# A change to a kernel

A Trainium2 kernel in Tile. Each change is traced through the code before it is run; then its result is given, and at the end why.

## The inputs

From the reference program:

~~~python
D_MODEL = 1024
BATCH = 1
SEQ = 256
DEPTH = 1
HEAD_DIM = 64
SB_HEADS = 8
MB_HEADS = 8
SB_WIDTH = SB_HEADS * HEAD_DIM
MB_WIDTH = MB_HEADS * HEAD_DIM
SB_QBLOCK = 128
MB_BLOCK = 256
MB_TOPK = 3
MB_QCHUNK = 64
REL_BUCKETS = 32
REL_MAX_DIST = 128
IN_WIDTH = 3 * SB_WIDTH + 3 * MB_WIDTH + 2 * D_MODEL
N_EXPERTS = 64
N_GROUPS = 8
TOPK_GROUPS = 4
TOPK_EXPERTS = 8
EXPERT_FF = 256
SHARED_FF = 256
ROUTED_SCALE = 2.5
MOE_ROW_BLOCK = 256
N_MOD = 6
EPS = 1e-6
NEG = -1e30
D_CONV = D_MODEL
CONV_WIDTH = 3
MLA_HEADS = 8
QK_NOPE = 128
QK_ROPE = 64
V_HEAD = 128
Q_LORA = 256
KV_LORA = 128
ROPE_THETA = 10000.0
Q_BLOCK = 128
MEM_LEN = 256
MEM_HEADS = 4
MEM_HEAD_DIM = D_MODEL // MEM_HEADS
N_EXPERTS_2 = 16
EXPERT_FF_2 = 1024
CAPACITY_FACTOR = 2
IN_COLS = 3 * D_CONV + Q_LORA + KV_LORA + QK_ROPE + 2 * D_MODEL
_drawn_inputs = setup_inputs
def setup_inputs(seed=0):
    out = dict(first_inputs(seed))
    for name, value in second_inputs(seed + 1).items():
        if name != "x":
            out[name + "_2"] = value
    return out
def setup_inputs(seed=0):
    import zlib
    import numpy as np
    out = dict(_drawn_inputs(seed))
    spreads = {}
    factors = {'norm_mix_g_2': 2.917,
     'conv_b_2': 4.249,
     'q_norm_g_2': 8.0,
     'kv_norm_g_2': 8.0,
     'b_gate_2': 8.0,
     'norm_mem_g_2': 8.0,
     'norm_memkv_g_2': 8.0,
     'norm_moe_g_2': 10.209,
     'norm_final_g_2': 8.031}
    for name, (base, spread) in spreads.items():
        noise = np.random.default_rng([zlib.crc32(name.encode()), seed]).standard_normal(out[name].shape)
        drawn = base * np.exp(spread * noise) if base else spread * noise
        out[name] = __import__('jax').numpy.asarray(drawn.astype(out[name].dtype))
    for name, factor in factors.items():
        out[name] = (out[name] * factor).astype(out[name].dtype)
    return out
~~~

## The kernel

This version passes the check below. Parts that the changes do not touch are left out, as marked.

~~~python
import math
from collections import deque
from contextlib import ExitStack, nullcontext
import numpy as np
import concourse.bass as bass
import concourse.tile as tile
from concourse import mybir
from concourse.masks import make_identity
F32 = mybir.dt.float32
F32R = mybir.dt.float32r
BF16 = mybir.dt.bfloat16
I32 = mybir.dt.int32
AF = mybir.ActivationFunctionType
ALU = mybir.AluOpType
AX = mybir.AxisListType.X
PSUM = bass.MemoryType.PSUM
DRAM = bass.MemoryType.DRAM
P = 128
T = 256
D = 1024
KD = D // P
# ... lines 22 to 38 stand in the diff
            out.append(g)
    return out
GROUP_PAIRS = _group_pairs()
TAP = None
def tap(nc, name, ap):
    if TAP is not None and name in TAP:
        nc.sync.dma_start(TAP[name], ap)
def body(tc, I, out):
    nc = tc.nc
    ctx = ExitStack()
    const = ctx.enter_context(tc.tile_pool(name="const", bufs=1))
    dram = ctx.enter_context(tc.tile_pool(name="dram", bufs=1, space=DRAM))
# ... lines 51 to 54 left out
    def bank(tag="d"):
        return banks["pool"].tile([P, 512], F32, name="ps_" + tag, tag=tag, bufs=banks["bufs"][tag])
    def big(slot, shape, dt, name):
        return const.tile(shape, dt, name=name, tag=f"m{slot}")
# ... lines 59 to 65 left out
    lanes = deque()
    def ring_tile():
        w = big(lanes[0], [P, 2048], F32, "w")
        lanes.rotate(-1)
        return w
    def add_lanes(*ids):
        lanes.extend(ids)
    def drop_lanes(*ids):
        for i in ids:
            lanes.remove(i)
    def load(src):
        w = ring_tile()
        w = w[:, :src.shape[-1]]
        nc.sync.dma_start(w, src)
        return w
    def cload(name, shape, dt=F32, eng=None):
        t = const.tile(shape, dt, name="c_" + name)
        (eng or nc.scalar).dma_start(t, I[name])
        return t
    vec = cload("vec", list(I["vec"].shape), eng=nc.sync)
    xT = big(0, [P, KD, T], F32, "xT")
    def col(name, n):
        o = VEC[name]
        return vec[:, o:o + n]
    ident = const.tile([P, P], F32, name="ident")
    make_identity(nc, ident)
# ... lines 92 to 96 left out
    nc.vector.tensor_add(ident2, ident[:, :64], ident[:, 64:])
    ident32 = const.tile([P, 32], F32, name="ident32")
    nc.vector.tensor_add(ident32, ident2[:, :32], ident2[:, 32:])
    iota = col("iota", P)
    iotac = col("iotac", 1)
    slotc = lambda n: col("iotac" if n == 1 else f"slot{n}", 1)
    own = lambda n: col(f"own{n}", 2 * n)
    before = const.tile([P, T], BF16, name="before")
    nc.gpsimd.memset(before, 1.0)
    nc.gpsimd.affine_select(out=before, in_=before, pattern=[[1, T]], base=0, channel_multiplier=-1,
                            compare_op=ALU.is_gt, fill=0.0)
    after = const.tile([64, 64], F32, name="after")
    nc.gpsimd.memset(after, 1.0)
    nc.gpsimd.affine_select(out=after, in_=after, pattern=[[-1, 64]], base=0, channel_multiplier=1,
                            compare_op=ALU.is_gt, fill=0.0)
# ... lines 112 to 114 left out
    def squares(pool, acc, src, ks, scale=None, eng=None):
        for k in ks:
            sq = acc if k == 0 else pool.tile([P, T], F32, name="sq", tag="t1", bufs=5)
            last = nc.scalar.activation(sq, src[:, k], AF.Square, scale=1.0 if scale is None else scale[:, k:k + 1])
            if k:
                (eng or nc.gpsimd).tensor_add(acc, acc, sq)
        return last
    def token_sums(acc):
        ps = bank("t")
# ... lines 124 to 126 left out
    def rsqrt_of(pool, ms, width, after=None):
# ... lines 128 to 138 left out
        nc.scalar.activation(y, y, AF.Exp, scale=-0.5)
# ... lines 140 to 146 left out
        ps = bank(tag)
# ... lines 148 to 151 left out
    def order(late, early):
        tc.add_manual_dep(late.ins, early.ins.name,
# ... lines 154 to 167 left out
    def split(src, hi, lo, eng=nc.vector):
# ... lines 169 to 195 left out
        def chunk(self, w, nk, ncols, eng=nc.vector):
# ... lines 197 to 226 left out
    mem_k = big(1, [P, KD, T], F32, "mem_k")
# ... lines 228 to 237 left out
    def ada(ps, u, first, last, pair):
        for half in range(2):
            w = load(I["w_ada"][2 * pair + half]).rearrange("p (k n) -> p k n", k=4)
            for j in range(4):
                mm = nc.tensor.matmul(ps[32 * j:32 * j + 32], scz[:, 4 * half + j, 31 - u:63 - u], w[:, j],
# ... lines 243 to 254 left out
    hm = big(2, [P, KD, T], F32, "hm")
# ... lines 256 to 270 left out
    rmc = const.tile([P, 2], F32, name="rmc")
# ... lines 272 to 296 left out
    for i in range(4):
        mm = ada(ps_a, i, i == 0, i == 3, i)
# ... lines 299 to 305 left out
    bias = big(11, [P, 8, 256], F32, "bias")
    for i in range(4):
        ps = bank("t")
# ... lines 309 to 323 left out
    caprow = const.tile([1, 64], F32, name="caprow")
    nc.gpsimd.dma_start(caprow, I["caprow"])
    qk = {}
    for nm, slot in (("sb", 3), ("mb", 4)):
# ... lines 328 to 375 left out
    def scores(lhs, rhs, n, i0, l0, nl, r0, nr, stop=True):
# ... lines 377 to 383 left out
    def softplus(ps, nq, name):
# ... lines 385 to 387 left out
        nc.scalar.activation(t, t, AF.Exp, scale=-1.0)
        nc.scalar.activation(t, t, AF.Ln, bias=1.0)
        sp = (keep() if nq == P else spl()).rearrange("p (h q) -> p h q", q=nq)
        nc.vector.scalar_tensor_tensor(sp.rearrange("p h q -> p (h q)"), f, 0.0, t, op0=ALU.max, op1=ALU.add)
        nc.gpsimd.affine_select(out=sp, in_=sp, pattern=[[0, 512 // nq], [1, nq]], base=0, channel_multiplier=-1,
                                compare_op=ALU.is_gt, fill=0.0)
        return sp
    def stick(ps, nq):
        a = (keep() if nq == P else aTs()).rearrange("p (h q) -> p h q", q=nq)
        nc.scalar.activation(a, ps, AF.Exp)
        nc.gpsimd.affine_select(out=a, in_=a, pattern=[[0, 512 // nq], [1, nq]], base=0, channel_multiplier=-1,
                                compare_op=ALU.is_gt, fill=0.0)
        return a
    def av(nm, v, j, a0, a1):
        ps = bank("t").rearrange("p (a t) -> p a t", a=2)
# ... lines 403 to 429 left out
    def mb_p(n, i0, qb):
        nk = P * (qb + 1)
        pss = scores(qk["q_mb"], qk["k_mb"], n, i0, qb * P, P, 0, nk)
        ps_ = []
        for r in range(2):
            s = pa.tile([P, n, nk], F32, name="mb_s", tag="t512", bufs=3)
            nc.vector.tensor_add(s, pss[r], bias[:, 2 * i0 + r:2 * (i0 + n - 1) + r + 1:2, T - nk:])
            m = pa.tile([P, n], F32, name="mb_m", tag="mbm", bufs=4)
            nc.vector.reduce_max(m, s, axis=AX)
            nc.vector.tensor_scalar(m, m, -1.0, 0.0, op0=ALU.mult, op1=ALU.add)
            l = pa.tile([P, n], F32, name="mb_l", tag="mbl", bufs=4)
            for i in range(n):
                nc.scalar.activation(s[:, i], s[:, i], AF.Exp, bias=m[:, i:i + 1], accum_out=l[:, i:i + 1])
            nc.vector.reciprocal(l, l)
            p = (keep() if nk == P else spl()).rearrange("p (h q) -> p h q", h=n)
            for i in range(n):
                nc.gpsimd.tensor_scalar(p[:, i], s[:, i], l[:, i:i + 1], 0.0, op0=ALU.mult, op1=ALU.add)
            ps_.append(p)
# ... lines 448 to 450 left out
    for j in range(2):
        p1 = mb_p(2, 2 * j, 1)
        a0 = []
        for r in range(2):
            ps = bank("t").rearrange("p (h q) -> p h q", h=2)
            for i in range(2):
                nc.tensor.transpose(ps[:, i, :P], p0[r][:, 2 * j + i], ident)
                nc.tensor.transpose(ps[:, i, P:], p1[r][:, i, :P], ident)
            a = aTs().rearrange("p (h q) -> p h q", h=2)
            nc.vector.tensor_copy(a, ps)
            a0.append(a)
        ps = bank("t").rearrange("p (h q) -> p h q", h=4)
        for r in range(2):
            for i in range(2):
                nc.tensor.transpose(ps[:, 2 * r + i], p1[r][:, i, P:], ident)
# ... lines 466 to 472 stand in the diff
        g_chunk(sg_sb[:, 2 * c:2 * c + 2], c, raw=True)
        more_ada()
    nc.scalar.activation(sg_sb, sg_sb, AF.Sigmoid)
    ada_cols(ps_a2, 4, 8)
    A2 = const.tile([P, KD], F32, name="A2")
    nc.vector.scalar_tensor_tensor(A2, mod[:, 4], 1.0, col("norm2_g", KD), op0=ALU.add, op1=ALU.mult)
    B2 = mod[:, 3]
    ps = bank("t")
# ... lines 481 to 494 left out
    for c in range(2):
        gts = []
        for u in range(2):
            gts.append(gmb().rearrange("p (a t) -> p a t", a=2))
# ... lines 499 to 505 left out
    b2row = big(6, [P, D], F32, "b2row")
    for q in range(2):
        ps = bank("t")
        for k in range(4):
            nc.tensor.matmul(ps[:, k * P:(k + 1) * P], B2[:, 4 * q + k:4 * q + k + 1].to_broadcast([P, P]), ident,
                             start=True, stop=True)
        nc.vector.tensor_copy(b2row[:, q * 512:(q + 1) * 512], ps)
    hx = big(7, [P, KD, T + 1], F32, "hx")
    nc.vector.tensor_copy(hx[:, :, T], B2)
    h2 = hx[:, :, :T]
    acc = pa.tile([P, T], F32, name="acc", tag="acc", bufs=2)
    ps_lg = bank("s")
    for c in range(4):
        def ev_x(j, ps):
            for a in range(2):
                k = 2 * c + a
                nc.vector.scalar_tensor_tensor(xT[:, k], ps[:, a], mod[:, 2, k:k + 1], xT[:, k],
                                               op0=ALU.mult, op1=ALU.add)
        SP.feat(I["w_out"][c], m_hi, m_lo, 256, KD, ev_x)
        squares(pa, acc, xT, (2 * c, 2 * c + 1), eng=nc.vector if c == 3 else nc.gpsimd)
        for k in (2 * c, 2 * c + 1):
            r = 64 * (k % 2)
            nc.tensor.matmul(ps_lg[r:r + 64, :T], wra[:, k], xT[:, k], start=(k < 2), stop=(k >= KD - 2),
# ... lines 529 to 538 stand in the diff
    lgT = pa.tile([P, T], F32, name="lgT")
    nc.vector.tensor_copy(lgT, ps_lg[:, :T])
    ps = bank("t").rearrange("p (b e) -> p b e", b=2)
    score = const.tile([P, 2, 64], F32, name="score")
    for b in range(2):
        nc.tensor.matmul(ps[:, b, :64], lgT[:, b * P:(b + 1) * P], ident2, start=True, stop=True)
        nc.vector.scalar_tensor_tensor(score[:, b], ps[:, b, :64], r2[:, b:b + 1], b0, op0=ALU.mult, op1=ALU.add)
    r2row = rows(const.tile([P, T], F32, name="r2row"), r2)
    b1.close()
    b2 = ExitStack()
    open_banks(b2, "b2", d=1, t=2, g=1, u=1, y=2, c=1)
# ... lines 550 to 562 stand in the diff
    for b in range(2):
        for q in range(2):
            s = slice(q * 512, (q + 1) * 512)
            t = pe.tile([P, 512], F32, name="htt", tag="yy")
            nc.scalar.activation(t, raws[2 * b + q], AF.Copy, scale=r2c[:, b:b + 1])
# ... lines 568 to 589 left out
    nc.vector.tensor_scalar(gn, gm, 1.0, -NEG, op0=ALU.subtract, op1=ALU.mult)
# ... lines 591 to 603 left out
    nc.vector.tensor_copy(selb, sel)
    cc = pm.tile([64, 1], F32, name="cc")
    ps = bank("t").rearrange("p (u e) -> p u e", u=2)
    for b in range(2):
# ... lines 608 to 616 stand in the diff
    nc.vector.tensor_scalar(same, crow, cc, 0.0, op0=ALU.is_equal, op1=ALU.add)
    nc.vector.tensor_mul(same, same, after)
    nc.vector.tensor_add(gtr, gtr, same)
    pos = pm.tile([64, 1], F32, name="pos")
    nc.vector.reduce_sum(pos, gtr, axis=AX)
    perm = pm.tile([64, 64], F32, name="perm")
    nc.vector.tensor_scalar(perm, iota[:64, :64], pos, 0.0, op0=ALU.is_equal, op1=ALU.add)
    permb = pm.tile([64, 64], BF16, name="permb")
    nc.vector.tensor_copy(permb, perm)
    ec = pm.tile([64, 2, 32], F32, name="ec")
    nc.vector.tensor_copy(ec[:, 0], iotac[:64].to_broadcast([64, 32]))
    nc.vector.tensor_copy(ec[:, 1], cc.to_broadcast([64, 32]))
    ps = bank("t").rearrange("p (u n) -> p u n", u=2)
    for u in range(2):
        idx_pe = nc.tensor.matmul(ps[:32, u, :64], ec[:, u], perm, start=True, stop=True)
# ... lines 632 to 637 left out
    ws = pm.tile([P, 2], F32, name="ws")
    nc.vector.reduce_sum(ws, wt, axis=AX)
    nc.vector.reciprocal(ws, ws)
    for b in range(2):
        nc.vector.tensor_scalar(wt[:, b], wt[:, b], ws[:, b:b + 1], 2.5, op0=ALU.mult, op1=ALU.mult)
    ps = bank("t")
    nc.tensor.matmul(ps[:64, :T], selb[:, 0], before, start=True, stop=False)
    nc.tensor.matmul(ps[:64, P:T], selb[:, 1], before[:, :P], start=False, stop=True)
    ps2 = bank("t").rearrange("p (u t) -> p u t", u=2)
# ... lines 647 to 652 stand in the diff
    rkT = pm.tile([64, T], F32, name="rkT")
    nc.vector.scalar_tensor_tensor(rkT, ps[:64, :T], 1.0, selT, op0=ALU.add, op1=ALU.mult)
    nc.vector.tensor_scalar(rkT, rkT, 1.0, 0.0, op0=ALU.subtract, op1=ALU.add)
    rkTb = pm.tile([64, T], BF16, name="rkTb")
    nc.vector.tensor_copy(rkTb, rkT)
    over = pm.tile([1, 64], F32, name="over")
    nc.vector.tensor_tensor(over, cso, caprow, op=ALU.is_gt)
    flag = pm.tile([1, 1], F32, name="flag")
    nc.vector.reduce_max(flag, over, axis=AX)
    flagi = pm.tile([1, 1], I32, name="flagi")
    nc.vector.tensor_copy(flagi, flag)
# ... lines 664 to 732 stand in the diff
        src = tensor[bass.ds(reg, 1)] if half is None else tensor[bass.ds(reg, 1), half]
        issued.append(nc.sync.dma_start(w, src.rearrange("e p n -> p (e n)")).ins)
# ... lines 735 to 741 stand in the diff
            cap = P // n
            for b in range(2):
                g_dve[:] = [nc.vector.tensor_tensor(
                    G[:, b, g].rearrange("p (e s) -> p e s", e=n),
                    iota[:, None, :cap].to_broadcast([P, n, cap]),
                    rkS[:, b, i0:i0 + n, None].to_broadcast([P, n, cap]), op=ALU.is_equal)]
        return G
    def expert_pair(groups, G):
        xg = big(xgs[0], [P, KD, 2 * P], F32, "xg")
        xgs.rotate(1)
# ... lines 752 to 759 left out
            nc.scalar.copy(xg[:, 2 * q:2 * q + 2], ps)
        for g, (i0, n) in enumerate(groups):
            expert_group(i0, n, G[:, :, g], xg[:, :, g * P:(g + 1) * P])
    def expert_group(i0, n, G, xg):
# ... lines 764 to 770 stand in the diff
        ps = bank("t")
        for j in range(n):
            c = permb[:, i0 + j:i0 + j + 1]
            nc.tensor.matmul(ps[cap * j:cap * (j + 1), :T],
# ... lines 775 to 777 left out
        nc.vector.tensor_scalar(S, ps[:, :T], slotc(n), 0.0, op0=ALU.is_equal, op1=ALU.add)
        ps = bank("t")
        for b in range(2):
            nc.tensor.matmul(ps[:, :2 * n], G[:, b], wS[:, b, i0:i0 + n].rearrange("p e u -> p (e u)"),
                             start=(b == 0), stop=(b == 1))
        wsl = pe.tile([P, 1], F32, name="wsl", tag="wsl")
        if n > 1:
            wm = pe.tile([P, 2 * n], F32, name="wm", tag="wm")
            nc.vector.tensor_mul(wm, ps[:, :2 * n], own(n))
            nc.vector.reduce_sum(wsl, wm, axis=AX)
        else:
# ... lines 789 to 803 stand in the diff
        nc.vector.scalar_tensor_tensor(act, pg[:, 256:], wsl, sl, op0=ALU.mult, op1=ALU.mult)
        pt = bank("t")
        for f in range(2):
# ... lines 807 to 813 stand in the diff
        for h in range(2):
            py = bank("y")
            for f in range(2):
                for j in range(n):
                    nc.tensor.matmul(py[cap * j:cap * (j + 1)], aT[:, f, cap * j:cap * (j + 1)],
                                     wd[j][:, f, h * 512:(h + 1) * 512], start=(f == 0), stop=(f == 1), **tp(j))
            split(py, yh[:, h * 512:(h + 1) * 512], yl[:, h * 512:(h + 1) * 512])
        for q in range(KD // 2):
# ... lines 822 to 826 left out
            if i0 == GROUP_PAIRS[0][0][0]:
                nc.vector.tensor_copy(y1[:, 2 * q:2 * q + 2], ps)
            else:
                nc.vector.tensor_add(y1[:, 2 * q:2 * q + 2], ps, y1[:, 2 * q:2 * q + 2])
    G = slots(GROUP_PAIRS[0])
# ... lines 832 to 859 stand in the diff
        h2 = big(xgs[0], [P, KD, T], F32, "h2")
        for k in range(KD):
            nc.vector.scalar_tensor_tensor(h2[:, k], xT[:, k], A2[:, k:k + 1], r2row, op0=ALU.mult, op1=ALU.mult)
            nc.scalar.activation(h2[:, k], h2[:, k], AF.Identity, bias=B2[:, k:k + 1])
        with tc.For_i(0, 64, 1) as e:
            wc = pe.tile([P, 2], F32, name="wc", tag="wsl2")
            nc.sync.dma_start(wc, wov_d[bass.ds(e, 1)].rearrange("e (b p) -> p (e b)", p=P))
            ws = [eload(I["w_gu"], e, half).rearrange("p (k n) -> p k n", k=4) for half in range(2)]
            wd = eload(I["w_down_e"], e, None).rearrange("p (f n) -> p f n", f=2)
            aT = pe.tile([P, 2, T], F32, name="aTf", tag="yy")
            for b in range(2):
                pg = bank("u")
                for k in range(KD):
                    nc.tensor.matmul(pg, h2[:, k, b * P:(b + 1) * P], ws[k // 4][:, k % 4],
                                     start=(k == 0), stop=(k == KD - 1))
                sl = pe.tile([P, 256], F32, name="slf", tag="sl")
                nc.scalar.activation(sl, pg[:, :256], AF.Silu)
                act = pe.tile([P, 256], F32, name="actf", tag="act")
                nc.vector.scalar_tensor_tensor(act, pg[:, 256:], wc[:, b:b + 1], sl, op0=ALU.mult, op1=ALU.mult)
                pt = bank("t").rearrange("p (f s) -> p f s", f=2)
                for f in range(2):
                    nc.tensor.transpose(pt[:, f, :P], act[:, f * P:(f + 1) * P], ident)
                nc.vector.tensor_copy(aT[:, :, b * P:(b + 1) * P], pt[:, :, :P])
            for q in range(KD // 2):
                ps = bank("c").rearrange("p (a t) -> p a t", a=2)
                for a in range(2):
                    k = 2 * q + a
                    for f in range(2):
                        nc.tensor.matmul(ps[:, a], wd[:, f, k * P:(k + 1) * P], aT[:, f], start=(f == 0),
                                         stop=(f == 1))
                nc.vector.tensor_add(y1[:, 2 * q:2 * q + 2], ps, y1[:, 2 * q:2 * q + 2])
    del issued[:]
    for gp in GROUP_PAIRS[FB:]:
        expert_pair(gp, slots(gp))
    tap(nc, "y1", y1)
# ... lines 895 to 901 stand in the diff
    nc.gpsimd.dma_start(cos2, I["cos"])
    sin2 = pb.tile([P, T], F32, name="sin2")
    nc.gpsimd.dma_start(sin2, I["sin"])
    fg = col("final_g", KD)
    fgm = pb.tile([P, KD], F32, name="fgm")
    nc.vector.tensor_mul(fgm, fg, col("norm_mix_g", KD))
    h_hi = big(8, [P, KD, T], F32R, "h_hi")
    h_lo = big(9, [P, KD, T], F32R, "h_lo")
    def scaled_split(k, g):
        nc.scalar.activation(h_hi[:, k], xT[:, k], AF.Copy, scale=g[:, k:k + 1])
        nc.vector.scalar_tensor_tensor(h_lo[:, k], xT[:, k], g[:, k:k + 1], h_hi.bitcast(F32)[:, k],
                                       op0=ALU.mult, op1=ALU.subtract)
    for k in range(KD):
        nc.vector.scalar_tensor_tensor(xT[:, k], y1[:, k], mod[:, 5, k:k + 1], xT[:, k], op0=ALU.mult, op1=ALU.add)
        scaled_split(k, fgm)
    acc, acc2 = [pb.tile([P, T], F32, name="acc", tag="acc", bufs=2) for _ in range(2)]
    squares(pb, acc, xT, range(KD))
    last = squares(pb, acc2, xT, range(KD), scale=fg, eng=nc.vector)
    r1 = rsqrt_of(pb, token_sums(acc), D, last)
    m2 = pb.tile([P, 2], F32, name="m2")
    nc.vector.tensor_mul(m2, r1, r1)
    nc.vector.tensor_mul(m2, m2, token_sums(acc2))
    r12 = rsqrt_of(pb, m2, D)
# ... lines 925 to 953 left out
    def conv():
        for c in range(4):
# ... lines 956 to 959 left out
            def ev_v(j, ps):
# ... lines 961 to 963 left out
                for a in range(2):
                    k = 2 * c + a
                    cw = lambda u: col("conv_w", 24)[:, 8 * u + k:8 * u + k + 1]
                    y = yc[:, a]
                    nc.scalar.activation(y, vp[:, a, 1:T + 1], AF.Identity, scale=cw(1),
                                         bias=col("conv_b", KD)[:, k:k + 1])
                    nc.vector.scalar_tensor_tensor(y, vp[:, a, 0:T], cw(0), y, op0=ALU.mult, op1=ALU.add)
                    nc.vector.scalar_tensor_tensor(y, vp[:, a, 2:T + 2], cw(2), y, op0=ALU.mult, op1=ALU.add)
# ... lines 972 to 977 left out
            yield
            SP.feat(I["w_in2"][8 + c], h_hi, h_lo, 256, KD, ev_v)
            yield
            SP.feat(I["w_in2"][4 + c], h_hi, h_lo, 256, KD, ev_gb)
            yield
    cv = conv()
    for _ in range(2):
        next(cv)
    def low_norm(src, g, nk, width, into):
        r = rstd_of(pb, src, nk, width)
        for k in range(nk):
            hk = pb.tile([P, T], F32, name="hk", tag="t1", bufs=5)
            nc.vector.scalar_tensor_tensor(hk, src[:, k], g[:, k:k + 1], r, op0=ALU.mult, op1=ALU.mult)
# ... lines 991 to 993 left out
    cq_hi, cq_lo = low_norm(cq, col("q_norm_g", 2), 2, 256, (low[:, 0:2], low[:, 2:4]))
    ck_hi, ck_lo = low_norm(ckv, col("kv_norm_g", 1), 1, 128, (low[:, 4:5], low[:, 5:6]))
    next(cv)
# ... lines 997 to 999 left out
    v_ml = big(13, [P, 2, D], F32, "v_ml")
# ... lines 1001 to 1003 left out
    wk = load(I["w_ukv"])
# ... lines 1005 to 1010 left out
    def softmax(pool, ps, scale):
        m = pool.tile([P, 2], F32, name="sm_m", tag="smm", bufs=4)
        nc.vector.reduce_max(m, ps, axis=AX)
        nc.vector.tensor_scalar(m, m, -scale, 0.0, op0=ALU.mult, op1=ALU.add)
        l = pool.tile([P, 2], F32, name="sm_l", tag="sml", bufs=4)
        p = tsm().rearrange("p (b n) -> p b n", b=2)
        for b in range(2):
            nc.scalar.activation(p[:, b], ps[:, b], AF.Exp, bias=m[:, b:b + 1], scale=scale,
                                 accum_out=l[:, b:b + 1])
        nc.vector.reciprocal(l, l)
        for b in range(2):
            nc.gpsimd.tensor_scalar(p[:, b], p[:, b], l[:, b:b + 1], 0.0, op0=ALU.mult, op1=ALU.add)
        return p
    def flipped(p):
        pt = bank("t").rearrange("p (c q) -> p c q", c=2)
        for c in range(2):
            for b in range(2):
                nc.tensor.transpose(pt[:, c, b * P:(b + 1) * P], p[:, b, c * P:(c + 1) * P], ident)
# ... lines 1029 to 1031 left out
    for h in range(8):
        ps = bank("s").rearrange("p (b n) -> p b n", b=2)
# ... lines 1034 to 1038 left out
        next(cv, None)
# ... lines 1040 to 1044 left out
    for _ in cv:
        pass
    r1r = rows(pb.tile([P, T], F32, name="r1r"), r1)
    for k in range(KD):
        nc.vector.scalar_tensor_tensor(xT[:, k], xT[:, k], fg[:, k:k + 1], r1r, op0=ALU.mult, op1=ALU.mult)
    tap(nc, "xmid", xT)
# ... lines 1051 to 1056 stand in the diff
        def ev_sg(dst, c0):
            def f(j, ps):
                nc.vector.tensor_mul(dst, ps, rb)
                for a in range(2):
                    nc.scalar.activation(dst[:, a], dst[:, a], AF.Sigmoid,
                                         bias=col("b_gate", 16)[:, c0 + a:c0 + a + 1])
# ... lines 1063 to 1073 left out
    add_lanes(7, 20)
# ... lines 1075 to 1077 left out
    for c in range(4):
        def ev(j, ps):
            nc.vector.tensor_add(xT[:, 2 * c:2 * c + 2], ps, xT[:, 2 * c:2 * c + 2])
            for k in (2 * c, 2 * c + 1):
                scaled_split(k, col("norm_mem_g", KD))
# ... lines 1083 to 1085 left out
    add_lanes(11, 12)
    rm = rsqrt_of(pb, token_sums(acc), D, last)
# ... lines 1088 to 1091 left out
    def mem_scores(h):
        ps = bank("s").rearrange("p (b n) -> p b n", b=2)
        for b in range(2):
            for u in range(2):
                nc.tensor.matmul(ps[:, b], qm[:, 2 * h + u, b * P:(b + 1) * P], mem_k[:, 2 * h + u],
                                 start=(u == 0), stop=(u == 1))
        return softmax(pb, ps, 1.0 / 16.0)
    def mem_out(h, p):
        a = flipped(p)
        po = bank("t").rearrange("p (u q) -> p u q", u=2)
        for u in range(2):
            for c in range(2):
                nc.tensor.matmul(po[:, u], mem_v[:, c, (2 * h + u) * P:(2 * h + u + 1) * P], a[:, c],
# ... lines 1105 to 1123 left out
    for c in range(4):
# ... lines 1125 to 1127 left out
        squares(pb, acc, xT, (2 * c, 2 * c + 1), eng=nc.vector if c == 3 else nc.gpsimd)
        for k in (2 * c, 2 * c + 1):
            nc.scalar.activation(h3[:, k], xT[:, k], AF.Copy, scale=col("norm_moe_g", KD)[:, k:k + 1])
# ... lines 1131 to 1135 left out
    nc.vector.tensor_copy(r3, rsqrt_of(pb, token_sums(acc), D))
# ... lines 1137 to 1140 left out
    ps = bank("t").rearrange("p (b e) -> p b e", b=2)
# ... lines 1142 to 1148 left out
    pm = b4.enter_context(tc.tile_pool(name="pm2", bufs=1))
# ... lines 1150 to 1152 left out
    nc.vector.reduce_max(mx, lg2, axis=AX)
# ... lines 1154 to 1161 left out
    ps = bank("t")
# ... lines 1163 to 1185 left out
    ps = bank("t").rearrange("p (b e) -> p b e", b=2)
# ... lines 1187 to 1190 left out
    G = big(15, [P, 2, E2, C2E], F32R, "G2")
# ... lines 1192 to 1198 left out
    ps = bank("t").rearrange("p (q n) -> p q n", q=4)
# ... lines 1200 to 1207 left out
    nc.vector.reduce_sum(wqs, wq, axis=AX)
    ps = bank("t").rearrange("p (e q) -> p e q", e=4)
# ... lines 1210 to 1229 left out
        ps = bank("g")
# ... lines 1231 to 1237 left out
        ps = bank("t")
# ... lines 1239 to 1259 left out
        py = bank("y")
# ... lines 1261 to 1284 left out
    r = rstd_of(pm, xT, KD, D, table=True, fast=True)
    of = big(10, [P, KD, T], F32, "of")
    for k in range(KD):
        nc.vector.scalar_tensor_tensor(of[:, k], xT[:, k], col("norm_final_g", KD)[:, k:k + 1], r,
                                       op0=ALU.mult, op1=ALU.mult)
# ... lines 1290 to 1297 left out
def _chunks(w, nk, ncols, pmajor):
    n = w.shape[1]
    w = w.reshape(P, nk, n) if pmajor else w.reshape(nk, P, n).transpose(1, 0, 2)
    return np.ascontiguousarray(
        w.reshape(P, nk, n // ncols, ncols).transpose(2, 0, 1, 3).reshape(n // ncols, P, nk * ncols))
def _t5_tables():
    dist = 255 - np.arange(384)
    n = np.maximum(dist, 0)
    nf = np.maximum(n, 1).astype(np.float32)
    large = 16 + (np.log(nf / np.float32(16)) / np.float32(math.log(8.0)) * np.float32(16)).astype(np.int32)
    b = np.where(n < 16, n, np.minimum(large, 31))
    oneh = (b[None, :] == np.arange(32)[:, None]) & (dist >= 0)[None, :]
    mask = np.where(dist >= 0, 0.0, NEG).astype(np.float32)
    return oneh.astype(np.float32), np.ascontiguousarray(np.broadcast_to(mask, (8, 384)))
def _rope_tables():
    inv = 1.0 / (np.float32(10000.0) ** (np.arange(0, 64, 2, dtype=np.float32) / np.float32(64)))
    ang = inv.astype(np.float32)[:, None] * np.arange(T, dtype=np.float32)[None]
    c, s = np.cos(ang), np.sin(ang)
    return (np.ascontiguousarray(np.concatenate([c, c, c, c]).astype(np.float32)),
            np.ascontiguousarray(np.concatenate([-s, s, -s, s]).astype(np.float32)))
def layout(inp):
    g = {k: np.asarray(v) for k, v in inp.items()}
    o = {}
    o["xT"] = np.ascontiguousarray(g["x"][0].T).reshape(P, KD, T)
    cols = []
    def addv(name, a):
        VEC[name] = sum(c.shape[1] for c in cols)
        cols.append(a)
    addv("c", g["c"][0].reshape(P, KD))
    addv("b_ada", g["b_ada"][0].reshape(6, P, KD).transpose(1, 0, 2).reshape(P, 48))
    for nm in ("norm1_g", "norm2_g"):
        addv(nm, g[nm][0].reshape(P, KD))
    addv("final_g", g["final_g"].reshape(P, KD))
    for nm in ("norm_mix_g", "norm_mem_g", "norm_memkv_g", "norm_moe_g"):
        addv(nm, g[nm + "_2"][0].reshape(P, KD))
    addv("norm_final_g", g["norm_final_g_2"].reshape(P, KD))
    addv("q_norm_g", g["q_norm_g_2"][0].reshape(2, P).T)
    addv("kv_norm_g", g["kv_norm_g_2"][0].reshape(1, P).T)
    addv("conv_w", g["conv_w_2"][0].reshape(24, P).T)
    addv("conv_b", g["conv_b_2"][0].reshape(KD, P).T)
    addv("b_gate", g["b_gate_2"][0].reshape(16, P).T)
    o["memT"] = np.ascontiguousarray(g["mem_2"][0].T).reshape(P, KD, T)
    w2 = g["w_in_2"][0]
    w2 = np.concatenate([w2[:, :3520], w2[:, 3456:3520], w2[:, 3520:]], axis=1)
# ... lines 1342 to 1349 left out
    o["w_ukv"] = np.ascontiguousarray(ukv.transpose(0, 2, 1, 3)).reshape(P, 2048)
    o["cos"], o["sin"] = _rope_tables()
    o["w_mem_q"] = _chunks(g["w_mem_q_2"][0], KD, 256, True)
    o["w_mem_kv"] = _chunks(g["w_mem_kv_2"][0], KD, 256, True)
    o["w_mem_out"] = _chunks(_perm_out(g["w_mem_out_2"][0]), KD, 256, False)
    o["w_router2"] = np.ascontiguousarray(g["w_router_2"][0].reshape(P, KD, 16))
    gu = np.stack([g["w_exp_gate_2"][0].reshape(16, P, KD, 4, 256), g["w_exp_up_2"][0].reshape(16, P, KD, 4, 256)],
                  axis=4)
    o["w_gu2"] = np.ascontiguousarray(gu.transpose(0, 2, 1, 3, 4, 5)).reshape(16, KD, P, 2048)
    o["w_down2"] = np.ascontiguousarray(
        _perm_out(g["w_exp_down_2"][0]).reshape(16, 4, 2, P, D).transpose(0, 1, 3, 2, 4)).reshape(16, 4, P, 2 * D)
    pidx = np.arange(P)
    addv("iotac", pidx[:, None].astype(np.float32))
    for n in (2, 4):
        cap = P // n
# ... lines 1365 to 1372 stand in the diff
    o["w_gu"] = np.ascontiguousarray(
        gu.reshape(N_EXP, P, 2, 4, 512).transpose(0, 2, 1, 3, 4)).reshape(N_EXP, 2, P, 2048)
    o["w_down_e"] = np.ascontiguousarray(
        _perm_out(g["w_down_e"][0]).reshape(N_EXP, 2, P, D).transpose(0, 2, 1, 3)).reshape(N_EXP, P, 2 * D)
# ... lines 1377 to 1382 stand in the diff
    o["w_ada"] = np.ascontiguousarray(wa).reshape(24, P, 2048)
    o["w_in"] = _chunks(g["w_in"][0], KD, 256, True)
    o["w_branch_sb"] = _chunks(g["w_branch_sb"][0], 4, 512, False)
    o["w_branch_mb"] = _chunks(g["w_branch_mb"][0], 4, 512, False)
    o["w_out"] = _chunks(_perm_out(g["w_out"][0]), KD, 256, False)
    oneh, dmask = _t5_tables()
    o["t5"] = np.zeros((32, 776), np.float32)
# ... lines 1390 to 1393 left out
def kernel(**inputs):
    import concourse.bacc as bacc
    from concourse.bass_utils import run_bass_kernel_spmd
    nc = bacc.Bacc("TRN2", target_bir_lowering=False, num_devices=1)
    arrays = {k: np.ascontiguousarray(v) for k, v in layout(inputs).items()}
# ... lines 1399 to 1405 left out
    return np.ascontiguousarray(y.reshape(D, T).T)[None]
~~~

## The check

Each version is built for the chip and then run in the instruction-level simulator with its race detector on. The run must end, and the outputs must be finite and agree with the reference within bounds. A version can fail by a data race, a semaphore race, a deadlock, NaN or inf, wrong values, a read of memory that it has not written, or a refusal by the build. The simulator fills memory that was never written with NaN and refuses most reads of bytes that still belong to an earlier tile. Tile gives a tile its slot at its first write; tiles of one tag take their slots in the order in which the code first writes them, while other ready work may be reordered; a deadlock over slots is found when the kernel is built.

## Change 1, to the kernel above

~~~diff
--- before.py
+++ after.py
@@ -22,17 +22,18 @@
 EPS = 1e-6
 NEG = -1e30
 FB = 9
+FILL = {1: (0,), 2: (1, 0), 4: (2,)}
 N_EXP = 64
-N1, N2 = 4, 36
+NF, N1, N2 = 2, 4, 34
 CAP1, CAP2, CAP4 = 128, 64, 32
 def _group_pairs():
-    s = [(i, 1) for i in range(N1)]
-    p = [(N1 + 2 * i, 2) for i in range(N2 // 2)]
-    q = [(N1 + N2 + 4 * i, 4) for i in range((N_EXP - N1 - N2) // 4)]
+    s = [(NF + i, 1) for i in range(N1)]
+    p = [(0, NF)] + [(NF + N1 + 2 * i, 2) for i in range(N2 // 2)]
+    q = [(NF + N1 + N2 + 4 * i, 4) for i in range((N_EXP - NF - N1 - N2) // 4)]
     out = []
     while s or p or q:
         g = []
-        for lst in (p, p) if len(out) < 4 or (len(p) > 2 and len(out) % 2) or not q else (q, s if s else p):
+        for lst in (p, p) if len(out) < 4 or not q or (len(out) % 2 and len(p) - 2 >= len(q) - len(s)) else (q, s or p):
             if lst:
                 g.append(lst.pop(0))
         if g:
@@ -466,7 +467,9 @@
         a1 = aTs().rearrange("p (h q) -> p h q", h=4)
         nc.vector.tensor_copy(a1, ps)
         av("mb", v_mb, j, a0, [a1[:, 2 * r:2 * r + 2] for r in range(2)])
-    add_lanes(10, 12, 13)
+    mem_kd = dram.tile([P, KD, T], F32, name="mem_kd")
+    nc.sync.dma_start(mem_kd, mem_k)
+    add_lanes(10, 12, 13, 1)
     gmb = quarters(11, "gmb")
     sg_sb = big(7, [P, KD, T], F32, "sg_sb")
     for c in range(4):
@@ -529,10 +532,21 @@
                              tile_position=(0, r))
             nc.scalar.activation(h2[:, k], xT[:, k], AF.Copy, scale=A2[:, k:k + 1])
     tap(nc, "x1", xT)
-    drop_lanes(10, 12, 13)
-    wv = [big(10 + c, [P, 2048], F32, "wv") for c in range(4)]
-    for c in range(4):
-        nc.sync.dma_start(wv[c], I["w_mem_kv"][4 + c])
+    drop_lanes(10)
+    wide = deque((10, 11, 16))
+    extra = deque([I["w_mem_kv"][4 + c] for c in range(4)] + [I["w_up_sh"], I["w_down_sh"]])
+    parked = deque()
+    def park(eng=nc.gpsimd):
+        if extra:
+            w = big(wide[0], [P, 2048], F32, "wx")
+            wide.rotate(-1)
+            eng.dma_start(w, extra.popleft())
+            parked.append(w)
+    for _ in range(2):
+        park(nc.sync)
+    shg = load(I["w_gate_sh"])
+    fixed = [load(I["w_gu"][e, u]) for u in range(2) for e in range(NF)] + [load(I["w_down_e"][e]) for e in range(NF)]
+    park(nc.sync)
     r2 = rsqrt_of(pa, token_sums(acc), D, sig_last[0])
     r2c = const.tile([P, 2], F32, name="r2c")
     nc.gpsimd.tensor_copy(r2c, r2)
@@ -550,13 +564,75 @@
     pm = b2.enter_context(tc.tile_pool(name="pm", bufs=1))
     pe = b2.enter_context(tc.tile_pool(name="pe", bufs=2))
     y1 = big(6, [P, KD, T], F32, "y1")
+    sgl = pm.tile([P, 2, T], F32, name="sgl")
+    sgb = pm.tile([P, 2, 2], F32, name="sgb")
+    def shared(ps, w, a):
+        w = w.rearrange("p (k n) -> p k n", k=KD)
+        for k in range(KD):
+            nc.tensor.matmul(ps[:, :T + 1], w[:, k, a * P:(a + 1) * P], hx[:, k], start=(k == 0), stop=(k == KD - 1))
+            yield
+    def shared_act(u, a, ps):
+        b = sgb[:, u, a:a + 1]
+        nc.vector.tensor_copy(b, ps[:, T:T + 1])
+        t = pe.tile([P, T], F32, name="sgt", tag="act")
+        nc.vector.tensor_mul(t, ps[:, :T], r2row)
+        if u == 0:
+            nc.scalar.activation(sgl[:, a], t, AF.Silu, bias=b)
+        else:
+            nc.vector.scalar_tensor_tensor(sgl[:, a], t, b, sgl[:, a], op0=ALU.add, op1=ALU.mult)
+    mem_v = None
+    def values():
+        nonlocal mem_v
+        mem_v = big(5, [P, 2, D], F32, "mem_v")
+        for c in range(4):
+            w = parked.popleft().rearrange("p (k n) -> p k n", k=KD)
+            for b in range(2):
+                ps = bank("d")
+                for k in range(KD):
+                    nc.tensor.matmul(ps[:, :256], hm[:, k, b * P:(b + 1) * P], w[:, k], start=(k == 0),
+                                     stop=(k == KD - 1))
+                    if k < KD - 1:
+                        yield
+                nc.scalar.activation(mem_v[:, b, 256 * c:256 * c + 256], ps[:, :256], AF.Copy, scale=rmc[:, b:b + 1])
+                if b == 0:
+                    yield
+            yield park
+    def shared_down():
+        w = parked.popleft().rearrange("p (f n) -> p f n", f=2)
+        for j in range(4):
+            ps = bank("d").rearrange("p (a t) -> p a t", a=2)
+            for a in range(2):
+                o = (2 * j + a) * P
+                for f in range(2):
+                    nc.tensor.matmul(ps[:, a], w[:, f, o:o + P], sgl[:, f], start=(f == 0), stop=(f == 1))
+                    yield
+            nc.vector.tensor_add(y1[:, 2 * j:2 * j + 2], ps, y1[:, 2 * j:2 * j + 2])
+    def pieces():
+        for a in range(2):
+            yield from shared(gate[a], shg, a)
+        yield from values()
+        w = parked.popleft()
+        for a in range(2):
+            ps = bank("d")
+            yield from shared(ps, w, a)
+            shared_act(1, a, ps)
+        yield from shared_down()
+    gate = [bank("y") for _ in range(2)]
+    todo = pieces()
+    def fill(after, n=1):
+        for _ in range(n):
+            with tc.issue_after(after.ins):
+                then = next(todo, None)
+            if then:
+                then()
     raws = []
     for b in range(2):
         for q in range(2):
             ps = bank("cdug"[2 * b + q])
             for k in range(4):
-                nc.tensor.transpose(ps[:, k * P:(k + 1) * P], h2[:, 4 * q + k, b * P:(b + 1) * P], ident)
+                raw_pe = nc.tensor.transpose(ps[:, k * P:(k + 1) * P], h2[:, 4 * q + k, b * P:(b + 1) * P], ident)
             raws.append(ps)
+    fill(raw_pe, 5)
     score_act = nc.scalar.activation(score, score, AF.Sigmoid)
     ht_hi = big(8, [P, 2, D], F32R, "ht_hi")
     ht_lo = big(9, [P, 2, D], F32R, "ht_lo")
@@ -608,9 +684,10 @@
         nc.tensor.matmul(ps[:64, 0, :64], onesb[:, :64], selb[:, b], start=(b == 0), stop=(b == 1))
     for b in range(2):
         count_pe = nc.tensor.matmul(ps[:64, 1, :1], selb[:, b], onesb[:, :1], start=(b == 0), stop=(b == 1))
-    nc.vector.tensor_copy(cc, ps[:64, 1, :1])
+    fill(count_pe, 5)
+    nc.vector.tensor_add(cc, ps[:64, 1, :1], col("first_c", 1)[:64])
     crow = pm.tile([64, 64], F32, name="crow")
-    nc.vector.tensor_copy(crow, ps[:64, 0, :64])
+    nc.vector.tensor_add(crow, ps[:64, 0, :64], col("first_r", 64)[:64])
     gtr = pm.tile([64, 64], F32, name="gtr")
     nc.vector.tensor_scalar(gtr, crow, cc, 0.0, op0=ALU.is_gt, op1=ALU.add)
     same = pm.tile([64, 64], F32, name="same")
@@ -647,6 +724,7 @@
     for b in range(2):
         nc.tensor.transpose(ps2[:64, 0, b * P:(b + 1) * P], sel[:, b], ident)
         rank_pe = nc.tensor.transpose(ps2[:64, 1, b * P:(b + 1) * P], wt[:, b], ident)
+    fill(rank_pe, 4)
     sw = pm.tile([64, 2, T], F32, name="sw")
     nc.vector.tensor_copy(sw, ps2[:64])
     selT, wT = sw[:, 0], sw[:, 1]
@@ -664,69 +742,24 @@
     ps = bank("t").rearrange("p (u b n) -> p u b n", u=2, b=2)
     for b in range(2):
         nc.tensor.matmul(ps[:, 0, b, :64], rkT[:, b * P:(b + 1) * P], perm, start=True, stop=True)
-        nc.tensor.matmul(ps[:, 1, b, :64], wT[:, b * P:(b + 1) * P], perm, start=True, stop=True)
+        last_pe = nc.tensor.matmul(ps[:, 1, b, :64], wT[:, b * P:(b + 1) * P], perm, start=True, stop=True)
+    fill(last_pe, 6)
     rkS = pm.tile([P, 2, 64], F32, name="rkS")
     nc.vector.tensor_copy(rkS, ps[:, 0, :, :64])
     wS = pm.tile([P, 2, 64, 2], F32R, name="wS")
     nc.scalar.copy(wS[:, :, :, 0], ps[:, 1, :, :64])
     nc.vector.tensor_sub(wS[:, :, :, 1], ps[:, 1, :, :64], wS.bitcast(F32)[:, :, :, 0])
     capc = pm.tile([64, 1], F32, name="capc")
-    lt = pm.tile([64, 2], F32, name="lt")
-    nc.vector.tensor_scalar(lt[:, 0:1], pos, float(N1), float(CAP1 - CAP2), op0=ALU.is_lt, op1=ALU.mult)
-    nc.vector.tensor_scalar(lt[:, 1:2], pos, float(N1 + N2), float(CAP2 - CAP4), op0=ALU.is_lt, op1=ALU.mult)
-    nc.vector.tensor_add(capc, lt[:, 0:1], lt[:, 1:2])
+    lt = pm.tile([64, 3], F32, name="lt")
+    nc.vector.tensor_scalar(lt[:, 0:1], pos, float(NF + N1), float(CAP1 - CAP2), op0=ALU.is_lt, op1=ALU.mult)
+    nc.vector.tensor_scalar(lt[:, 1:2], pos, float(NF + N1 + N2), float(CAP2 - CAP4), op0=ALU.is_lt, op1=ALU.mult)
+    nc.vector.tensor_scalar(lt[:, 2:3], pos, float(NF), float(CAP2 - CAP1), op0=ALU.is_lt, op1=ALU.mult)
+    nc.vector.reduce_sum(capc, lt, axis=AX)
     nc.vector.tensor_scalar(capc, capc, float(CAP4), 0.0, op0=ALU.add, op1=ALU.add)
     wov = pm.tile([64, T], F32, name="wov")
     nc.vector.scalar_tensor_tensor(wov, rkT, capc, wT, op0=ALU.is_ge, op1=ALU.mult)
     wov_d = dram.tile([64, T], F32, name="wov_d")
     nc.gpsimd.dma_start(wov_d, wov)
-    sgl = pm.tile([P, 2, T], F32, name="sgl")
-    sgb = pm.tile([P, 2, 2], F32, name="sgb")
-    def shared(ps, u, a):
-        w = shw[u].rearrange("p (k n) -> p k n", k=KD)
-        for k in range(KD):
-            nc.tensor.matmul(ps[:, :T + 1], w[:, k, a * P:(a + 1) * P], hx[:, k], start=(k == 0), stop=(k == KD - 1))
-            yield
-    def shared_act(u, a, ps):
-        b = sgb[:, u, a:a + 1]
-        nc.vector.tensor_copy(b, ps[:, T:T + 1])
-        t = pe.tile([P, T], F32, name="sgt", tag="act")
-        nc.vector.tensor_mul(t, ps[:, :T], r2row)
-        if u == 0:
-            nc.scalar.activation(sgl[:, a], t, AF.Silu, bias=b)
-        else:
-            nc.vector.scalar_tensor_tensor(sgl[:, a], t, b, sgl[:, a], op0=ALU.add, op1=ALU.mult)
-    shw = [load(I["w_gate_sh"])]
-    gate = [bank("y") for _ in range(2)]
-    list(shared(gate[0], 0, 0))
-    with tc.issue_after(rank_pe.ins):
-        list(shared(gate[1], 0, 1))
-    mem_v = None
-    def values():
-        nonlocal mem_v
-        mem_v = big(5, [P, 2, D], F32, "mem_v")
-        for c in range(4):
-            w = wv[c].rearrange("p (k n) -> p k n", k=KD)
-            for b in range(2):
-                ps = bank("d")
-                for k in range(KD):
-                    nc.tensor.matmul(ps[:, :256], hm[:, k, b * P:(b + 1) * P], w[:, k], start=(k == 0),
-                                     stop=(k == KD - 1))
-                    if k < KD - 1:
-                        yield
-                nc.scalar.activation(mem_v[:, b, 256 * c:256 * c + 256], ps[:, :256], AF.Copy, scale=rmc[:, b:b + 1])
-                yield
-    def shared_down():
-        w = shw[2].rearrange("p (f n) -> p f n", f=2)
-        for j in range(4):
-            ps = bank("d").rearrange("p (a t) -> p a t", a=2)
-            for a in range(2):
-                o = (2 * j + a) * P
-                for f in range(2):
-                    nc.tensor.matmul(ps[:, a], w[:, f, o:o + P], sgl[:, f], start=(f == 0), stop=(f == 1))
-                    yield
-            nc.vector.tensor_add(y1[:, 2 * j:2 * j + 2], ps, y1[:, 2 * j:2 * j + 2])
-    add_lanes(16)
     xgs, yys = deque((3, 4)), deque((14, 15))
     def eload(tensor, reg, half):
         w = ring_tile()
@@ -735,7 +768,6 @@
         return w
     issued = []
     g_dve = []
-    todo = iter(())
     def slots(groups):
         G = pe.tile([P, 2, 2, P], F32R, name="G", tag="G")
         for g, (i0, n) in enumerate(groups):
@@ -764,7 +796,7 @@
         cap = P // n
         tp = lambda j: dict(tile_position=(0, cap * j)) if n > 1 else {}
         regs, first = [], []
-        for j in range(n):
+        for j in range(n if i0 else 0):
             with tc.issue_after(issued[-8]) if len(issued) >= 8 else nullcontext():
                 regs.append(nc.sync.value_load(idx[0:1, i0 + j:i0 + j + 1], min_val=0, max_val=63))
             first.append(eload(I["w_gu"], regs[j], 0))
@@ -789,15 +821,17 @@
             nc.vector.reduce_sum(wsl, ps[:, :2], axis=AX)
         pg = bank("u")
         for half in range(2):
-            ws = [w.rearrange("p (k n) -> p k n", k=4)
-                  for w in (first if half == 0 else [eload(I["w_gu"], r, 1) for r in regs])]
+            if i0 == 0:
+                ws = fixed[NF * half:NF * half + NF]
+            else:
+                ws = first if half == 0 else [eload(I["w_gu"], r, 1) for r in regs]
+            ws = [w.rearrange("p (k n) -> p k n", k=4) for w in ws]
             for k in range(4):
                 for j in range(n):
                     mm = nc.tensor.matmul(pg[cap * j:cap * (j + 1)], xg[:, 4 * half + k, cap * j:cap * (j + 1)],
                                      ws[j][:, k], start=(half == 0 and k == 0), stop=(half == 1 and k == 3),
                                      **tp(j))
-                with tc.issue_after(mm.ins):
-                    next(todo, None)
+                fill(mm, FILL[n][k % len(FILL[n])])
         sl = pe.tile([P, 256], F32, name="sl", tag="sl")
         nc.scalar.activation(sl, pg[:, :256], AF.Silu)
         act = pe.tile([P, 256], F32, name="act", tag="act")
@@ -807,7 +841,8 @@
             nc.tensor.transpose(pt[:, f * P:(f + 1) * P], act[:, f * P:(f + 1) * P], ident)
         aT = pe.tile([P, 2, P], F32, name="aT2", tag="aT2")
         nc.scalar.copy(aT.rearrange("p f s -> p (f s)"), pt[:, :256])
-        wd = [eload(I["w_down_e"], r, None).rearrange("p (f n) -> p f n", f=2) for r in regs]
+        wd = fixed[2 * NF:] if i0 == 0 else [eload(I["w_down_e"], r, None) for r in regs]
+        wd = [w.rearrange("p (f n) -> p f n", f=2) for w in wd]
         yy = big(yys[0], [P, 2, D], F32R, "yy")
         yys.rotate(1)
         yh, yl = yy[:, 0], yy[:, 1]
@@ -832,28 +867,16 @@
     with tc.issue_after(g_dve[0].ins):
         for a in range(2):
             shared_act(0, a, gate[a])
-    free = {2: (12,), 3: (13, 2), 4: (10,), 5: (11,)}
-    def pieces():
-        yield from values()
-        for a in range(2):
-            ps = bank("d")
-            yield from shared(ps, 1, a)
-            shared_act(1, a, ps)
-        yield from shared_down()
-    todo = pieces()
-    add_lanes(4, 15)
+    free = {3: (2, 10), 4: (11, 7), 5: (16,)}
+    lanes.extendleft((15, 4))
     for i, gp in enumerate(GROUP_PAIRS[:FB]):
         expert_pair(gp, G)
         if i == 0:
             drop_lanes(4, 15)
-        if i < 2:
-            shw.append(big(10 + i, [P, 2048], F32, "shw"))
-            nc.sync.dma_start(shw[-1], I[("w_up_sh", "w_down_sh")[i]])
         add_lanes(*free.get(i, ()))
         if i + 1 < FB:
             G = slots(GROUP_PAIRS[i + 1])
-    for _ in todo:
-        pass
+    print('left', len(list(todo)))
     todo = iter(())
     fl = nc.values_load(flagi[0:1, 0:1], min_val=0, max_val=1)
     with tc.If(fl > 0):
@@ -895,7 +918,7 @@
     b2.close()
     b3 = ExitStack()
     open_banks(b3, "b3", d=2, s=3, t=3)
-    drop_lanes(2, 10, 11, 12, 13, 20)
+    drop_lanes(1, 2, 7, 10, 11, 12, 13, 20)
     SP = Split(3, 4, 14)
     pb = b3.enter_context(tc.tile_pool(name="pb", bufs=1))
     cos2 = pb.tile([P, T], F32, name="cos2")
@@ -1051,6 +1074,8 @@
     m_hi = big(11, [P, KD, T], F32R, "m_hi")
     m_lo = big(12, [P, KD, T], F32R, "m_lo")
     add_lanes(13)
+    mem_k = big(1, [P, KD, T], F32, "mem_k")
+    nc.sync.dma_start(mem_k, mem_kd)
     for c in range(4):
         s = slice(2 * c, 2 * c + 2)
         gc_, gm_ = [t512().rearrange("p (a t) -> p a t", a=2) for _ in range(2)]
@@ -1365,8 +1390,10 @@
         addv(f"slot{n}", (pidx % cap)[:, None].astype(np.float32))
         addv(f"own{n}", (pidx[:, None] // cap == np.arange(2 * n)[None] // 2).astype(np.float32))
     addv("iota", np.broadcast_to(np.arange(P, dtype=np.float32), (P, P)))
-    caps = np.where(np.arange(64) < N1, CAP1, np.where(np.arange(64) < N1 + N2, CAP2, CAP4))
-    o["caprow"] = caps.astype(np.float32)[None]
+    e = np.arange(64)
+    first = np.where(e < NF, 1000 * (NF - e), 0).astype(np.float32)
+    caps = np.where(e < NF, CAP2, np.where(e < NF + N1, CAP1, np.where(e < NF + N1 + N2, CAP2, CAP4)))
+    o["caprow"] = (first + caps).astype(np.float32)[None]
     o["w_router"] = g["w_router"][0].reshape(P, KD, N_EXP)
     o["router_bias"] = g["router_bias"]
     gu = np.concatenate([g["w_gate_e"][0], g["w_up_e"][0]], axis=-1)
@@ -1377,6 +1404,10 @@
     o["w_gate_sh"] = _chunks(g["w_gate_sh"][0], KD, 256, True)[0]
     o["w_up_sh"] = _chunks(g["w_up_sh"][0], KD, 256, True)[0]
     o["w_down_sh"] = _chunks(_perm_out(g["w_down_sh"][0]), 2, D, False)[0]
+    e = np.arange(P)
+    first = np.where(e < NF, 1000 * (NF - e), 0).astype(np.float32)
+    addv("first_c", first[:, None])
+    addv("first_r", np.broadcast_to(first[:64], (P, 64)))
     o["vec"] = np.ascontiguousarray(np.concatenate(cols, axis=1))
     wa = g["w_ada"][0].reshape(D, 6, P, KD).swapaxes(-1, -2).reshape(D, 6 * D)
     wa = wa.reshape(P, 2, 4, 12, 512).transpose(3, 1, 0, 2, 4)
~~~

### Trace

1. The diff, hunk by hunk.
 - Constants: `FILL`, `NF, N1, N2 = 2, 4, 34`, a new pairing rule.
 - After `av`: `mem_k` is copied to DRAM `mem_kd`, and slot 1 joins the lanes.
 - After `x1`: lanes 12, 13 and 1 stay. `park` cycles slots 10, 11, 16. `shg` and six `fixed` tiles come from the ring.
 - Before `raws`: `shared`, `values`, `shared_down`, `pieces` and `fill` move here. `gate` takes two "y" banks.
 - Counts: `first_c` and `first_r` are added to `cc` and `crow`.
 - `fill` calls of 5, 5, 4 and 6; `lt` becomes [64, 3].
 - Expert loop: no register loads for `i0 == 0`; `fill(mm, FILL[n][k % len(FILL[n])])`.
 - `free = {3: (2, 10), 4: (11, 7), 5: (16,)}`; 4 and 15 go to the front of the lanes.
 - b3: lanes 1 and 7 are dropped too, and `mem_k` is reloaded. Layout: `caprow` and two `vec` columns sets.

2. Pairing. Lists: s = 4 singles (positions 2..5), p = (0,2) plus 17 = 18, q = 24/4 = 6. Pairs 0..3 take p,p, leaving p 10. Pair 4 takes q,s; pair 5 has 8 >= 2, so p,p; pair 6 q,s; pair 7 has 6 >= 2, so p,p; pair 8 q,s; pair 9 p,p; pair 10 q,s; pair 11 has 2 >= 2, so p,p; pairs 12 and 13 take q,p. That makes 14 pairs with every list emptied. `GROUP_PAIRS[0][0][0]` is 0, so the first `y1` write is still the copy.

3. Do experts 0 and 1 really land in positions 0 and 1? The offsets are 2000 and 1000, and a count is at most 256, so both sort first in that order. `caprow` holds `first + caps`, and `cso` carries `cc`, so 2000 + count is compared with 2064. `capc` for pos < 2 is 64 - 32 + 32 + 64 - 64 = 64, which is CAP2. The numbers close. Both vec columns are added before `o["vec"]` is concatenated.

4. The generator `pieces`, by yields. Gate: 2 * 8 = 16. `values`: each c has 7 + 1 for b = 0 and 7 + 1 (`yield park`) for b = 1, so 16, and 64 over four c. Up: 16. Down: 4 * 2 * 2 = 16. Hence gate ends at 16, `values` at 80, up at 96, down at 112, and the 113th step does the last `y1` add.
 Parked tiles: c0, c1, c2 go to 10, 11, 16; the parks after c0, c1, c2 put c3 in 10, up in 11, down in 16. Each new tile follows the last traced read of the one it replaces, so the parking itself is ordered.

5. Steps taken before the expert loop: 5 + 5 + 4 + 6 = 20. The gate matmuls (16) are done when `shared_act(0, a, gate[a])` reads them, which closes that read. Four steps of `values` have begun.

6. Steps taken in the loop. `fill` stands at the level of `for k in range(4)`, inside `for half in range(2)`, so it runs 8 times a group. For n = 2, `(1, 0)` gives 1, 0, 1, 0 a half: 4 a group, 8 a pair. n = 4 gives 2 * 8 = 16; n = 1 gives 0. Cumulative totals: after pairs 0, 1, 2, 3: 28, 36, 44, 52; after pair 4: 68; pair 5: 76; pair 6: 92; pair 7: 100; pair 8: 116. So 113 is reached inside the nine pairs, and the `list(todo)` drain never skips a `park`.

7. Do the slots freed by `free` agree with that? After i = 3, `add_lanes(2, 10)` runs. Slot 2 is `hm`, read by `hm[:, k, b * P:(b + 1) * P]` until step 80; slot 10 holds wv of c3, read in steps 65 to 80. Only 52 steps have been taken, so `values` is at c = 2. After i = 4, slots 11 (up) and 7 (`hx`, read until step 96) are released at step 68. After i = 5, slot 16 (down, read until step 112) is released at 76. All five are too early.
 A check on the count: the old code took one step per k, 16 a pair, and released 2 and 13 after i = 3 at step 64, 10 at 80, 11 at 96, exactly the ends of `values`, up and down. The counting method therefore agrees with the earlier table. The new table would fit 16 a pair (84, 100, 116), not the 8 that `(1, 0)` gives.

8. Is slot 2 written before `hm` is finished? After pair 3 the lanes include 12, 13, 1, 20 and whichever initial lanes stand in left-out lines, with 2 and 10 appended at the end. Pair 4 makes 4 + 4 + 4 loads for its quad and 3 for its single, and pair 5 makes 12 more. With seven earlier lanes, load 8 of pair 4, the half-1 weight of expert j = 3, gets slot 2. Another modest ring length moves this by a few loads only.

9. What happens then. `big(2, ...)` in `ring_tile` has tag `m2`, one buffer. The new tile needs the release of `hm`, which depends on every reader of `hm`, including the matmuls of steps 53 to 80. Those are traced later, and `with tc.issue_after(after.ins)` puts the last of them behind `mm` of pairs 5 and 6 on the tensor queue. The `mm` of pair 6 needs `pg = bank("u")`, with one buffer, so it follows the release of pair 4's `pg`. Pair 4's `pg` needs the half-1 matmuls, which need the weight in slot 2. The cycle is: load into slot 2, release of `hm`, `values` matmuls, later `mm`, pair 4's `mm`, load into slot 2. No schedule breaks it.

10. Other places. Lanes 4 and 15: the pair-0 weights in 15 are read in half 0 before `yy` takes 15, so that order holds. `drop_lanes(1, 2, 7, 10, 11, 12, 13, 20)` finds each name if 20 is an initial lane, as the old line required. `mem_k` is reloaded before `mem_scores`, and its DRAM copy precedes the first lane use of slot 1. Slot 16's earlier holder and the initial lanes are in left-out lines.

11. Weighing. The early release of slots 2 and 10, then 7, 11 and 16, is certain and is met while the kernel is being scheduled, before any value exists. A slot deadlock found at the build is the forecast.

Verdict before the run: it deadlocks (chance of passing: 5 in 100).

### Result

The version deadlocked.

~~~text
DeadlockException: Deadlock detected!
Tile wx_4198 (needed by I-4199, InstDMACopy from kernel.py::543) is waiting for a slot of tag 'm16' of pool 'const' (bufs=1); all of that tag's slots are held by wx_2746.
Tile G_4624 (needed by I-4625, InstTensorTensor from kernel.py::776) is waiting for a slot of tag 'G' (without tag= or offset=, a tile's tag is its name) of pool 'pe' (bufs=2); all of that tag's slots are held by G_4046, G_4354.
Tile w_4183 (needed by I-4184, InstDMACopy from kernel.py::767) is waiting for a slot of tag 'm2' of pool 'const' (bufs=1); all of that tag's slots are held by hm_97.
If the tiles on a line above must be live at the same time, raise bufs= for their tag or give some of them another tag.
  line 1433, in kernel: with tile.TileContext(nc) as tc:
~~~

## Trying a fix

Steps 6, 7 and 9 found it: `w_4183` wants `m2` while `hm_97` still has readers. `wx_4198`, the down weight, waits in `m16` for `wx_2746`, tile c2; `G_4624` waits behind `G_4046` and `G_4354`. The `free` keys must follow `FILL`: 92, 100, 116 after pairs 6, 7, 8.

~~~diff
--- before.py
+++ after.py
@@ -868,5 +868,5 @@
         for a in range(2):
             shared_act(0, a, gate[a])
-    free = {3: (2, 10), 4: (11, 7), 5: (16,)}
+    free = {6: (2, 10), 7: (11, 7), 8: (16,)}
     lanes.extendleft((15, 4))
     for i, gp in enumerate(GROUP_PAIRS[:FB]):
~~~

Slots 2 and 10 now join at step 92, past their last reads at 80; 11 and 7 at 100, past 96; 16 at 116, past 112. Every release therefore rests on reads traced earlier, and the pacing stays. The ring is shorter through pairs 4 to 8, yet a quad needs only four weights live at once. Values, the sort offsets and the later reload of `mem_k` have not yet been run, a modest risk. Chance of passing: 86 in 100.

The patched version passed the check.

The run confirms that the five slots join the ring late enough once the `free` keys follow the new counts; the patched version was not run on a chip. The patch cures the fault and keeps the `FILL` pacing. It gives up the earlier growth of the ring: each of the five slots joins three pairs later than in change 1. Another place to mend is `FILL[2]`: one step for each `k` would fit change 1's keys 3, 4 and 5, by step 7's 84, 100 and 116, but no run tried it.

## Why change 1 failed

A tag with one buffer takes a new tile only after every traced reader of the old one, and `fill` queues later readers behind `mm`. This rule comes from the code and the message. Before the change every pair took the same number of steps, so a table keyed by pair number kept pace with the reads; with `FILL` it has to follow the summed steps.

On a chip. The build stops while the instructions are being ordered, so no program exists and nothing reaches a chip.

The trace in hindsight. The verdict was right and for the right cause; steps 6, 7 and 9 decided it, and the totals and the ends of the pieces recount correctly.

Step 9 is false in one range: "the matmuls of steps 53 to 80. Those are traced later". Half 0 of pair 4's quad takes steps 53 to 60 before the half-1 loads, so only 61 to 80 come later. The cycle already closes at steps 61 and 62, behind the half-1 matmuls of the same group.

Step 8's "seven earlier lanes" rested on left-out lines; the ids in the message agree with it. Step 10 left slot 16's earlier holder and the initial lanes open; the patched version keeps those lines and passed.

To carry over. When a change alters how many interleaved steps run per iteration, recount at each slot release keyed to the iteration number whether every read of that slot's old tile has already been traced, and whether later reads are ordered behind work that needs the new tile.
